# A change to a kernel

A Trainium2 kernel in raw Bass. Each change is traced through the code before it is run; then its result is given, and at the end why.

## The inputs

From the reference program:

~~~python
D_MODEL = 1024
BATCH = 1
SEQ = 512
DEPTH = 1
DEC_BATCH = 8
DEC_SEQ = 4
PAST_LEN = 2048
PAGE_SIZE = 128
D_MIX = D_MODEL
NSA_WIDTH = D_MIX // 2
GM_WIDTH = D_MIX - NSA_WIDTH
HEAD_DIM = 64
N_HEADS = NSA_WIDTH // HEAD_DIM
N_KV = 2
HPG = N_HEADS // N_KV
KV_WIDTH = N_KV * HEAD_DIM
L_BLK = 64
N_SEL = 16
WINDOW = 512
WIN_QBLK = 128
SEL_QBLK = 16
CMP_HIDDEN = 2 * HEAD_DIM
GM_DIM = 64
GM_GROUPS = GM_WIDTH // GM_DIM
CHUNK = 128
N_EGROUPS = 4
EXPERTS_PER_GROUP = 4
N_EXPERTS = N_EGROUPS * EXPERTS_PER_GROUP
TOP_K = 2
EXPERT_HIDDEN = 512
N_PROJ = NSA_WIDTH + 6 * KV_WIDTH + 3 * N_HEADS + 2 * GM_WIDTH
EPS = 1e-6
NEG_INF = -1e30
kernel_name = 'hymba_gmlp_nsa_hmoe_step'
~~~

The reference program's inputs, by name, type and shape:

~~~text
x_prompt: float32 [1, 512, 1024]
x_sample: float32 [8, 4, 1024]
cache_cmp_kv: float32 [1, 160, 128, 2, 2, 64]
cache_sel_kv: float32 [1, 160, 128, 2, 2, 64]
state_win_kv: float32 [1, 8, 512, 2, 2, 64]
page_table: int32 [8, 16]
norm1_g: float32 [1, 1024]
w_in: float32 [1, 1024, 2328]
pe_cmp: float32 [1, 2, 64, 64]
w_cmp1: float32 [1, 2, 4096, 128]
w_cmp2: float32 [1, 2, 128, 64]
gm_ln_g: float32 [1, 8, 64]
gm_ln_b: float32 [1, 8, 64]
w_spatial: float32 [1, 8, 128, 128]
b_spatial: float32 [1, 8, 128]
out_norm_g: float32 [1, 1024]
w_out: float32 [1, 1024, 1024]
norm2_g: float32 [1, 1024]
w_router_group: float32 [1, 1024, 4]
b_router_group: float32 [1, 4]
w_router_expert: float32 [1, 1024, 16]
b_router_expert: float32 [1, 16]
w_gate_e: float32 [1, 16, 1024, 512]
w_up_e: float32 [1, 16, 1024, 512]
w_down_e: float32 [1, 16, 512, 1024]
final_norm_g: float32 [1024]
~~~

## The kernel

This version passes the check below. Parts that the changes do not touch are left out, as marked.

~~~python
from contextlib import ExitStack
import numpy as np
import concourse.bass as bass
from concourse import mybir
F32 = mybir.dt.float32
I32 = mybir.dt.int32
U32 = mybir.dt.uint32
ALU = mybir.AluOpType
ACT = mybir.ActivationFunctionType
AX = mybir.AxisListType.X
P = 128
D = 1024
KD = D // P
SEQ = 512
NB, NT = 8, 4
NS = NB * NT
TOK = SEQ + NS
PT = SEQ // P
TILES = PT + 1
ROWS = [P] * PT + [NS]
# ... lines 21 to 24 left out
PBLK = SEQ // L
# ... lines 26 to 30 left out
CUT = [(1816, 2328), (1304, 1816), (0, 512), (512, 1024), (1024, 1304)]
BLK_V, BLK_U, BLK_Q, BLK_KC, BLK_KW = range(5)
WIN_SLOT = (4, 5, 4, 5, 4)
# ... lines 34 to 37 left out
FE = EH // P
CAP = 128
PASSES = -(-TOK // CAP)
EPS = 1e-6
# ... lines 42 to 45 left out
SLOT = 4096
CURW = NS
SELW = PAST + CURW
WINW = WIN + CURW
C_ID, C_ONE, C_TRI, C_HS = 0, 128, 256, 384
# ... lines 51 to 59 left out
C_IE = C_WS + NS
# ... lines 61 to 68 left out
def constants():
# ... lines 70 to 79 left out
    for hf in range(2):
        token = (hf * HALF + b) * NT + t
        for r in range(P):
            c[token[r], C_SG + hf * P + r] = 1
            c[r, C_SO + (hf * H + head[r]) * NS + token[r]] = 1
# ... lines 85 to 96 left out
    q = np.arange(NS)
    c[:NS, C_WS:C_WS + NS] = (q[:, None] // NT == q // NT) & (q[:, None] <= q)
# ... lines 99 to 105 left out
    c[:, C_CU:C_CU + NS] = np.where(mine & (back >= 0), slope[:, None] * back, BIG)
    dist = now[:, None] - (PAST - WIN + np.arange(WIN))
    c[:, C_WB:C_WB + WIN] = np.where(dist <= WIN, slope[:, None] * dist, BIG)
    j = np.arange(SEQ)
    back = p[:, None] - (j[None, :] - (SEQ - P))
# ... lines 111 to 114 left out
def hybrid_layer(nc, t, o):
    scratch_h2 = nc.dram_tensor("h2_rows", (TOK, D), F32, kind="Internal").ap()
    scratch_y = nc.dram_tensor("expert_rows", (E * CAP, D), F32, kind="Internal").ap()
    scratch_z = nc.dram_tensor("more_expert_rows", (E * (PASSES - 1) * CAP, D), F32, kind="Internal").ap()
    with ExitStack() as ctx:
# ... lines 120 to 122 left out
        def sem(name):
            if name not in sems:
                sems[name] = ctx.enter_context(nc.semaphore(name))
            return sems[name]
        ring = sb("ring", [P, 6, SLOT])
        xr = sb("xr", [P, 5120])
        qT = sb("qT", [P, HPG, TOK])
        ksT = sb("ksT", [P, TOK])
        kwT = sb("kwT", [P, TOK])
# ... lines 132 to 135 left out
        work = sb("work", [P, 3072])
        cst = sb("cst", [P, C_ND])
        gates = sb("gates", [P, TILES, 24])
        qbd = sb("qbd", [P, NB, 32])
        kcs = sb("kcs", [P, NB * BLKS])
        kcp = sb("kcp", [P, G * PBLK])
        vcp = sb("vcp", [P, W])
        w2 = sb("w2", [P, 2, HD])
        pe = sb("pe", [P, 2, 32])
        peb = sb("peb", [P, 2])
        vec = sb("vec", [P, 2 * KD])
        pages = sb("pages", [1, P], I32)
        small = sb("small", [P, 160])
        osm = sb("osm", [P, 2, HD])
        rt = sb("rt", [P, 512])
        ints = sb("ints", [P, 96], I32)
        slot_tokens = qbd[:, :, :].rearrange("p b n -> p (b n)")[:, 0:PASSES * E].bitcast(I32)
        slot_row = kcs[:, 0:CAP]
        slot_row_i = kcs[:, P:P + CAP].bitcast(I32)
        in_slot = work[:, 0:2 * TILES * P].rearrange("p (i k n) -> p i k n", i=TILES, k=2)
        token_of = work[:, 1280:1440].rearrange("p (k i e) -> p k i e", k=2, i=TILES)
        def vcs(b):
            r = 32 + 32 * (b // HALF)
            return kvn[r:r + 32, PT, P * (b % HALF):P * (b % HALF) + P]
        pb = [ctx.enter_context(nc.psum_tensor(f"pb{i}", [P, 512], F32)) for i in range(8)]
        ident = cst[:, C_ID:C_ID + P]
        ones = cst[:, C_ONE:C_ONE + P]
        xT = xr[:, 0:KD * TOK].rearrange("p (k n) -> p k n", k=KD)
        sq = [(ugr, vnr)[k // 4][:, (k % 4) * TOK:(k % 4 + 1) * TOK] for k in range(KD)]
# ... lines 165 to 171 stand in the diff
        w1 = ring[:, 0:2, :].rearrange("p s (l h) -> p s l h", h=P)
        hc = work[:, 0:1024].rearrange("p (c n) -> p c n", c=2)
        xp = ring[:, 4, 0:1024].rearrange("p (i c l n) -> p c i l n", i=PT, c=2, l=32)
        stg = work[:, 2048:3072].rearrange("p (s n) -> p s n", s=2)
        stk = work[:, 2048:3072].rearrange("p (s n) -> p s n", s=4)
        hp = small[:, 0:32].rearrange("p (c n) -> p c n", c=2)
        hrep = small[:, 32:96]
        lng = tabs[:, 0:512]
        lnb = tabs[:, 512:1024]
        wst = tabs[:, 1024:2048].rearrange("p (g n) -> p g n", g=GM)
        lsq = tabs[:, 2048:2560]
        wss = tabs[0:NS, 2560:2816].rearrange("p (g n) -> p g n", g=GM)
        bst = tabs[:, 2816:2824]
        bss = tabs[0:NS, 2824:2832]
        lst = tabs[:, 2832:2872]
        psel = xr[:, 0:SELW]
        ptsel = xr[:, SELW:SELW + PAST].rearrange("p (c n) -> p c n", c=PAGES)
        pwin = xr[:, SELW + PAST:SELW + PAST + WINW]
        ptwin = work[:, 0:512].rearrange("p (c n) -> p c n", c=4)
        ptcs = work[0:32, 512:640]
        ptcw = work[0:32, 640:768]
        ptc = [work[32 * (hf + 1):32 * (hf + 2), 768:896] for hf in range(2)]
        rank = work[:, 1024:2048].rearrange("p (a b) -> p a b", a=BLKS)
        earlier = work[:, 2048:3072]
        prob = [xr[:, 1024 * k:1024 * (k + 1)].rearrange("p (g n) -> p g n", g=G) for k in range(3)]
        pts = [xr[:, 3072 + 1024 * k:4096 + 1024 * k].rearrange("p (g n) -> p g n", g=G) for k in range(2)]
        xc = rt[:, 224:352]
        alibi = tabs[:, :].rearrange("p (h n) -> p h n", h=H)
        pcT = rt[:, 0:128]
        oT = work[:, 2560:3072]
        mixT = [work[:, 1024 * k:1024 * (k + 1)].rearrange("p (c n) -> p c n", c=KD) for k in range(2)]
        x2 = xr[:, :].rearrange("p (i n) -> p i n", i=TILES)
# ... lines 204 to 206 left out
        wr = work[:, 2048:2208].rearrange("p (c n) -> p c n", c=KD)
        br = work[:, 2208:2228]
# ... lines 209 to 215 left out
        WG, WU, WD = (2, 5), (3, 0), (4, 1)
        yg = [ring[:, 2 + n // 4, 1024 * (n % 4):1024 * (n % 4 + 1)] for n in range(2 * TILES)]
        gf = ring[:, 5, 0:1024]
# ... lines 219 to 238 left out
            return slice(64 * g, 64 * g + 64)
        def load_pages(eng, first, count, table, dst, name, at_once):
            def turn(j):
                for k in range(at_once):
                    page = eng.value_load(pages[0:1, bass.ds(j + first + k, 1)], min_val=0, max_val=NPOOL - 1)
                    eng.dma_start(dst[:, bass.ds(j * 256 + k * 256, 256)],
                                  table[bass.ds(page, 1), :, :].rearrange("o p n -> (o p) n")
                                  ).then_inc(sem(name), 16)
            if count == at_once:
                turn(0)
            else:
                with eng.Fori(0, count // at_once) as m:
                    turn(m * at_once)
        LATE = 3 * TILES
        heads_at_once = (4, 2, 1, 1)
        groups = [(i, br_, range(h, h + heads_at_once[i])) for i in range(PT) for br_ in range(2)
                  for h in range(0, HPG, heads_at_once[i])]
        CHUNKS = [range(0, 6), range(6, 22)]
        units_before = [sum(G * len(hs) for _, _, hs in groups[:s]) for s in range(len(groups) + 1)]
        def pair_ended(s):
            i, br_, hs = groups[s]
            return 2 * i + br_ if hs[-1] == HPG - 1 else None
        block = ctx.enter_context(nc.Block())
        @block.sync
        def _(sp):
            def load(dst, src, name):
                sp.dma_start(dst, src).then_inc(sem(name), 16)
            def w_in(nb):
                a, b = CUT[nb]
# ... lines 268 to 278 stand in the diff
            load(ring[:, 0:2, :], t["w1"], "w1_in")
            sp.wait_ge(sem("pages_in"), 16)
            load_pages(sp, 0, PAGES, t["cmp_pages"], cmp_dst, "cmp_in_sp", 4)
            w_in(BLK_U)
            load(lng, t["ln_g"].to_broadcast([P, 512]), "gm_in")
            load(lnb, t["ln_b"].to_broadcast([P, 512]), "gm_in")
            load(tabs[:, 1024:2048], t["ws_t"], "gm_in")
            load(tabs[0:NS, 2560:2816], t["ws_s"], "gm_in")
            load(bst, t["bs_t"], "gm_in")
            load(bss, t["bs_s"], "gm_in")
            for s in range(1, 4):
                sp.wait_ge(sem("proj_done"), TILES * s)
                w_in(s + 1)
                sp.wait_ge(sem("cmp_mm"), 2 * s)
                first = 32 * s
                load_pages(sp, first, PAGES, t["cmp_pages"], cmp_dst, "cmp_in_sp", 4)
                if s == 3:
                    rest = 2 * PAGES - PAGES - LATE
                    load_pages(sp, first + 2 * PAGES - rest, rest, t["cmp_pages"],
                               cmp_dst[:, (2 * PAGES - rest) * 256:], "cmp_in_sp", rest)
            def selected(hf):
                for q in range(0, HALF, 2):
                    if hf == 0:
                        if q == 0:
                            sp.wait_ge(sem("cmp_mm"), 8)
                        else:
                            sp.wait_ge(sem("proj_done"), TILES * 4)
                    elif q == 0:
                        sp.wait_ge(sem("samp_pv"), 1)
                    load_pages(sp, PAGES * (hf * HALF + q), PAGES, t["sel_pages"], ring[:, SEL_SLOT[q], :],
                               "sel_in%d" % q, 4)
                    if q == 0:
                        load(ring[:, hf, :].rearrange("p (q n) -> p q n", q=HALF),
# ... lines 312 to 316 left out
            load(earlier, t["earlier"], "earlier_in")
            sp.wait_ge(sem("gm_done"), 1)
            load(tabs[:, :], t["alibi"], "alibi_in")
            selected(1)
            sp.wait_ge(sem("earlier_free"), 2)
            load(earlier, t["earlier"], "earlier_in")
            sp.wait_ge(sem("samp_pv"), 2)
            load(ring[:, 0:2, :].rearrange("p s n -> p (s n)").rearrange("p (k n) -> p k n", k=KD),
                 t["w_out"].rearrange("(k p) n -> p k n", p=P), "wout_in")
            sp.wait_ge(sem("attn_done"), 1)
            for i in range(TILES):
                load(x2[0:ROWS[i], i, :], t["x"][i * P:i * P + ROWS[i], :], "xnat_in")
            load(wr, t["w_router"], "router_in")
            load(br, t["b_router"].to_broadcast([P, 20]), "router_in")
            load(g2, t["g2"].to_broadcast([P, D]), "router_in")
# ... lines 332 to 335 left out
            def gate(e, n, par, turn):
                after(sp, "g_mm", n - 1)
                load(ring[:, WG[par], :], slab("w_gate", e), "wg_in%d" % par)
            def up(e, n, par, turn):
                after(sp, "u_mm", n - 1)
                load(ring[:, WU[par], :], slab("w_up", e), "wu_in%d" % par)
# ... lines 342 to 344 left out
            def down(e, n, par, turn):
                after(sp, "y_mm", 2 * n - 2)
                load(ring[:, WD[par], :], slab("w_down", e), "wd_in%d" % par)
            gate_up(0, 0, 0, 0)
            down(0, 0, 0, 0)
            gate(1, 1, 1, 0)
            sp.wait_ge(sem("out_mm"), 2 * TILES)
            up(1, 1, 1, 0)
            down(1, 1, 1, 0)
            gate_up(2, 2, 0, 1)
            with sp.Fori(1, E // 2 - 1) as m:
                gate_up(2 * m + 1, 2 * m + 1, 1, m)
                down(2 * m, 2 * m, 0, m)
                gate_up(2 * m + 2, 2 * m + 2, 0, m + 1)
                down(2 * m + 1, 2 * m + 1, 1, m)
            gate_up(E - 1, E - 1, 1, E // 2 - 1)
            down(E - 2, E - 2, 0, E // 2 - 1)
            down(E - 1, E - 1, 1, E // 2 - 1)
            sp.wait_ge(sem("flag_ready"), 1)
            more = sp.value_load(ints[0:1, 80:81], min_val=0, max_val=1)
            with sp.If(more != 0):
                with sp.Fori(1, PASSES) as b:
                    expert_units(b, gate_up, sp, down)
            sp.wait_ge(sem("y_all"), 1)
            load(gf, t["gf"].to_broadcast([P, D]), "gf_in")
            for i in range(TILES):
                sp.wait_ge(sem("out_ready"), i + 1)
                dst = o[0][i * P:(i + 1) * P, :] if i < PT else o[1]
                sp.dma_start(dst, yg[2 * i][0:ROWS[i], :]).then_inc(sem("stored"), 16)
            sp.wait_ge(sem("stored"), 16 * TILES)
        @block.tensor
# ... lines 376 to 389 stand in the diff
                te.wait_ge(sem("peb_ready"), 1)
            def compress(s):
                last = s == 3
                te.wait_ge(sem("cmp_in_sp"), 16 * (5 * PAGES - LATE if last else PAGES * (s + 1)))
                te.wait_ge(sem("cmp_in_po"), 16 * (3 * PAGES + LATE if last else PAGES * (s + 1)))
                if s >= 1:
                    te.wait_ge(sem("hc_ready"), 2 * s)
                count = 2 * PAGES
                if last:
                    te.wait_ge(sem("turn_out"), 2 * TILES)
                    count += PT
                raw = ring[:, 2:5, :].rearrange("p s n -> p (s n)")[:, 0:256 * count].rearrange(
                    "p (j c l n) -> p c l j n", j=count, c=2, l=32)
                for c in range(2):
                    for l in range(32):
                        ins = mm(pb[6 + c][:, 0:4 * count], w1[:, c, l, :], raw[:, c, l, :, :], l == 0, l == 31)
                    ins.then_inc(sem("cmp_mm"), 1)
            def compress_last():
                te.wait_ge(sem("hc_ready"), 8)
                te.wait_ge(sem("pcmp_h"), 2)
                hcv = hc.rearrange("p c (j g n) -> p c j g n", g=G, n=2)
                for g in range(G):
                    mm(pb[6][64 * g:64 * g + 64, 0:256], w2[:, 0, :], hcv[:, 0, :, g, :])
                for b in range(NB):
                    for g in range(G):
                        r = 32 * (b // HALF)
                        ins = mm(pb[7][r:r + 32, 128 * (b % HALF) + 64 * g:128 * (b % HALF) + 64 * g + 64],
                                 hc[:, 1, 64 * b + 32 * g:64 * b + 32 * g + 32], w2[:, 1, :])
                ins.then_inc(sem("comp_mm"), 1)
            turn = {BLK_Q: 4, BLK_KC: 3, BLK_KW: 1}
# ... lines 420 to 427 stand in the diff
                if i == PT:
                    cols = (b - a) // 4
                    for k in range(KD):
                        for j in range(4):
                            ins = mm(pb[n % 4][NS * j:NS * j + NS, 0:cols], xT[:, k, SEQ:TOK],
                                     wv[:, k, cols * j:cols * j + cols], k == 0, k == KD - 1)
# ... lines 434 to 439 stand in the diff
                nb, i = divmod(n, TILES)
                rows = ROWS[i]
                t = n - BLK_Q * TILES
                te.wait_ge(sem("proj_out"), n + 1)
                if t >= 2:
                    te.wait_ge(sem("turn_out"), t - 1)
                bank = pb[4 + t % 2]
                for m in range(turn[nb]):
                    if nb == BLK_Q:
                        src = stg[0:rows, n % 2, 128 * m:128 * m + 128]
                    elif nb == BLK_KC:
                        src = stk[0:rows, i % 4, 128 * m:128 * m + 128] if m < 2 else kvn[0:rows, i, 0:128]
                    else:
                        src = kvn[0:rows, i, 256:384]
                    ins = nc.tensor.transpose(bank[:, 128 * m:128 * m + rows], src, ident[0:rows, 0:rows])
                ins.then_inc(sem("turned"), 1)
            def block_of(nb):
                for n in range(nb * TILES, (nb + 1) * TILES):
                    project(n)
                    if nb >= BLK_Q and n % TILES:
# ... lines 460 to 474 stand in the diff
            compress(0)
            block_of(BLK_U)
            compress(1)
            block_of(BLK_Q)
            te.wait_ge(sem("proj_out"), 3 * TILES)
            te.wait_ge(sem("turn_out"), TILES)
            te.wait_ge(sem("vn_ready"), 1)
            te.wait_ge(sem("ws_ready"), 2)
            for g in range(GM):
                mm(pb[g // 2][:, 256 * (g % 2):256 * (g % 2) + 256], wst[:, g, :], vn[:, 0:PT, 64 * g:64 * g + 64])
                ins = mm(pb[4][0:NS, 64 * g:64 * g + 64], wss[:, g, :], vn[0:NS, PT, 64 * g:64 * g + 64])
            ins.then_inc(sem("gm_mm"), 1)
            compress(2)
            te.wait_ge(sem("gm_done"), 1)
            block_of(BLK_KC)
            compress(3)
            block_of(BLK_KW)
            compress_last()
            te.wait_ge(sem("turn_out"), 3 * TILES)
            te.wait_ge(sem("hrep_ready"), 1)
            te.wait_ge(sem("pcmp_h"), 2)
            for g in range(G):
                mm(pb[4][64 * g:64 * g + 64, 0:PBLK], w2[:, 0, :], hp[:, 0, PBLK * g:PBLK * (g + 1)])
            for half in range(2):
                ins = mm(pb[4][64 * half:64 * half + 64, 64:128], hrep, w2[:, 1, :])
            ins.then_inc(sem("pcomp_mm"), 1)
            def sampled(hf):
                te.wait_ge(sem("qbd_ready"), 1)
# ... lines 503 to 512 left out
                for r, b in quarter:
                    mm(pb[5][r, 64:96], qbd[:, b, :], kwT[:, SEQ:TOK])
                for r, b in quarter:
                    ins = mm(pb[5][r, 96:128], qbd[:, b, :], ksT[:, SEQ:TOK])
                ins.then_inc(sem("samp_scores"), 1)
                te.wait_ge(sem("wst_in%d" % hf), 16)
                for q in range(HALF):
                    mm(pb[4][32 * q:32 * q + 32, :], qbd[:, hf * HALF + q, :], ring[:, hf, 1024 * q:1024 * q + 512])
# ... lines 521 to 524 left out
                mm(pb[7][:, 32:64], cst[:, C_HS:C_HS + P], small[:, 96:128]).then_inc(sem("imp_mm"), 1)
                nc.tensor.transpose(pb[6][0:32, 0:128], small[:, 96:128], ident)
                for q in range(HALF):
                    te.wait_ge(sem("sel_in%d" % q), 16 * PAGES * (hf + 1))
                for m in range(4):
                    for q, (r, b) in enumerate(quarter):
                        kt = ring[:, SEL_SLOT[q], :].rearrange("p (j n) -> p j n", j=PAGES)
# ... lines 532 to 547 left out
                for m in range(4):
                    for q, (r, b) in enumerate(quarter):
                        at = 1024 * q + 512 + 128 * m
                        mm(pb[6][r, 256:384], ptwin[:, m, r], ring[:, hf, at:at + 128], m == 0, False)
# ... lines 552 to 554 left out
                for m in range(PAGES):
                    for q, (r, b) in enumerate(quarter):
                        mm(pb[6][r, 128:256], ptsel[:, m, r], ring[:, SEL_SLOT[q], 256 * m + 128:256 * m + 256],
# ... lines 558 to 655 left out
            for hh in range(H):
                for hf in range(2):
                    at = C_SO + (hf * H + hh) * NS
                    ins = mm(pb[0][0:NS, 64 * hh:64 * hh + 64], cst[:, at:at + NS], osm[:, hf, :], hf == 0, hf == 1)
# ... lines 660 to 670 left out
            wo = ring[:, 0:2, :].rearrange("p s n -> p (s n)").rearrange("p (k n) -> p k n", k=KD)
            def out_product(i):
                te.wait_ge(sem("mixT_ready"), 8 * (i + 1))
                te.wait_ge(sem("wout_in"), 16)
                if i == PT:
                    te.wait_ge(sem("x2_ready"), 2 * PT - 2)
                    for k in range(KD):
                        for q in range(4):
                            ins = mm(pb[4 + 2 * PT % 3][NS * q:NS * q + NS, 0:256], mixT[i % 2][:, k, 0:NS],
# ... lines 680 to 723 left out
            for j in range(PT):
                ins = mm(pb[6][:, E * (j + 1):TILES * E], ones, oh[:, j:j + 1, :].to_broadcast([P, PT - j, E]),
                         False, j == PT - 1)
            ins.then_inc(sem("pos_mm"), 1)
            for j in range(PT):
                mm(pb[7][:, 0:E], ones, oh[:, j, :], j == 0, False)
            mm(pb[7][:, 0:E], ones[0:NS, :], oh[0:NS, PT, :], False, True).then_inc(sem("pos_mm"), 1)
# ... lines 731 to 738 left out
            def gate_up(e, n, par, turn):
# ... lines 740 to 743 left out
                                              xe[par][0:CAP, P * k:P * k + P], ident[0:CAP, 0:CAP])
                ins.then_inc(sem("xt_mm"), 1)
                te.wait_ge(sem("xt_ready"), 2 * n + 2)
                after(te, "h_ready", n)
                for slots, bank, weights, done in ((WG, 2, "wg_in", "g_mm"), (WU, 3, "wu_in", "u_mm")):
                    te.wait_ge(sem(weights + "%d" % par), 16 * (turn + 1))
                    wv = ring[:, slots[par], :].rearrange("p (k f) -> p k f", k=KD)
                    for f in range(FE):
                        for k in range(KD):
                            ins = mm(pb[bank][:, CAP * f:CAP * f + CAP], wv[:, k, P * f:P * f + P],
                                     xeT[par][:, k, 0:CAP], k == 0, k == KD - 1)
                    ins.then_inc(sem(done), 1)
            def down(e, n, par, turn):
                te.wait_ge(sem("h_ready"), n + 1)
                te.wait_ge(sem("wd_in%d" % par), 16 * (turn + 1))
                after(te, "y_out", 2 * n)
                wv = ring[:, WD[par], :].rearrange("p (f n) -> p f n", f=FE)
                for c in range(2):
                    for f in range(FE):
                        ins = mm(pb[4 + c][0:CAP, :], he[par][:, f, 0:CAP], wv[:, f, W * c:W * c + W], f == 0, f == FE - 1)
                    ins.then_inc(sem("y_mm"), 1)
            expert_units(0, gate_up, te, down)
            te.wait_ge(sem("flag_ready"), 1)
            more = te.value_load(ints[0:1, 80:81], min_val=0, max_val=1)
            with te.If(more != 0):
                for b in range(1, PASSES):
                    slot_table(b)
                with te.Fori(1, PASSES) as b:
                    expert_units(b, gate_up, te, down)
# ... lines 773 to 783 stand in the diff
                    bank = pb[6 + c]
                    if c == 0:
                        A(hc[:, c, P * s:P * s + P], bank[:, 0:128], ACT.Gelu_apprx_tanh,
                          bias=peb[:, c:c + 1]).then_inc(sem("hc_ready"), 1)
                        continue
                    for b in range(2):
                        at = P * s + 64 * b
                        ins = A(hc[:, c, at:at + 64].rearrange("p (g j n) -> p j g n", g=G, n=2),
                                bank[:, 64 * b:64 * b + 64].rearrange("p (j g n) -> p j g n", g=G, n=2),
                                ACT.Gelu_apprx_tanh, bias=peb[:, c:c + 1])
                    ins.then_inc(sem("hc_ready"), 1)
            def samples_projected(nb, n, bank):
                if nb == BLK_Q:
                    act.wait_ge(sem("turned"), PT - 1)
                elif nb == BLK_KC:
                    act.wait_ge(sem("turned"), TILES + 1)
                    act.wait_ge(sem("kvc_first"), 16)
                for j in range(4):
                    r = slice(NS * j, NS * j + NS)
                    if nb <= BLK_U:
                        ins = A((vn, ug)[nb][0:NS, PT, P * j:P * j + P], bank[r, 0:P], ACT.Gelu_apprx_tanh,
                                scale=rtok[r, PT:TILES])
                    elif nb == BLK_Q:
                        g, h = j // 2, 2 * (j % 2)
                        ins = A(stg[0:NS, n % 2, :].rearrange("p (h g d) -> p g h d", h=HPG, g=G)[:, g, h:h + 2],
                                bank[r, 0:P].rearrange("p (h d) -> p h d", h=2), ACT.Copy, scale=rsq[r, PT:TILES])
                    elif nb == BLK_KC:
                        dst = stk[0:NS, 0, P * j:P * j + P] if j < 2 else kvn[0:NS, PT, P * (j - 2):P * (j - 1)]
                        ins = A(dst, bank[r, 0:P], ACT.Copy, scale=rtok[r, PT:TILES])
                    else:
                        keys = min(70 * j + 70, 256) - 70 * j
                        ins = A(kvn[0:NS, PT, 256 + 70 * j:256 + 70 * j + keys], bank[r, 0:keys], ACT.Copy,
                                scale=rtok[r, PT:TILES])
                        if j == 3:
                            ins = A(gates[0:NS, PT, :], bank[r, keys:70], ACT.Copy, scale=rtok[r, PT:TILES])
                ins.then_inc(sem("proj_out"), 1)
            def projected(n):
                nb, i = divmod(n, TILES)
# ... lines 822 to 824 left out
                if i == PT:
                    samples_projected(nb, n, bank)
                elif nb <= BLK_U:
                    A((vn, ug)[nb][0:rows, i, :], bank[0:rows, :], ACT.Gelu_apprx_tanh, scale=rtok[0:rows, i:i + 1]).then_inc(sem("proj_out"), 1)
                elif nb == BLK_Q:
                    if i >= 2:
                        act.wait_ge(sem("turned"), i - 1)
                    for g in range(G):
                        ins = A(stg[0:rows, n % 2, :].rearrange("p (h g d) -> p g h d", h=HPG, g=G)[:, g],
# ... lines 834 to 836 left out
                elif nb == BLK_KC:
                    if i == 0:
                        act.wait_ge(sem("turned"), TILES)
                    A(stk[0:rows, i % 4, :], bank[0:rows, 0:256], ACT.Copy, scale=rtok[0:rows, i:i + 1])
                    A(kvn[0:rows, i, 0:256], bank[0:rows, 256:512], ACT.Copy, scale=rtok[0:rows, i:i + 1]).then_inc(sem("proj_out"), 1)
                else:
                    A(kvn[0:rows, i, 256:512], bank[0:rows, 0:256], ACT.Copy, scale=rtok[0:rows, i:i + 1])
                    A(gates[0:rows, i, :], bank[0:rows, 256:280], ACT.Copy, scale=rtok[0:rows, i:i + 1]).then_inc(sem("proj_out"), 1)
            def block_of(nb):
                for n in range(nb * TILES, (nb + 1) * TILES):
                    projected(n)
            act.wait_ge(sem("rs_ready"), 1)
            block_of(BLK_V)
# ... lines 850 to 855 left out
            act.wait_ge(sem("recip"), 2)
            A(lst, lst, ACT.Sqrt).then_inc(sem("rstd"), 1)
# ... lines 858 to 860 left out
            for i in range(TILES):
                A(ov[0:ROWS[i], i, :], ug[0:ROWS[i], i, :], ACT.Square,
# ... lines 863 to 865 left out
            for c in range(2):
                A(hp[:, c, :].rearrange("p (g i b) -> p i g b", g=G, i=PT),
# ... lines 868 to 872 left out
            A(gates[:, :, :], gates[:, :, :], ACT.Exp, scale=-1.0).then_inc(sem("gate_exp"), 1)
# ... lines 874 to 877 left out
            def sampled(hf):
                act.wait_ge(sem("samp_biased"), 3 * hf + 1)
                A(small[:, 96:128], small[:, 96:128], ACT.Exp, scale=-1.0, bias=small[:, 128:129],
                  accum_out=small[:, 131:132]).then_inc(sem("pc_exp"), 1)
                act.wait_ge(sem("samp_biased"), 3 * hf + 2)
                A(pwin, pwin, ACT.Exp, scale=-1.0, bias=small[:, 130:131],
                  accum_out=small[:, 133:134]).then_inc(sem("pw_ready"), 1)
# ... lines 885 to 889 left out
                A(psel, psel, ACT.Exp, scale=-1.0, bias=small[:, 129:130],
                  accum_out=small[:, 132:133]).then_inc(sem("ps_ready"), 1)
            def compressed_exp(c):
                act.wait_ge(sem("pcx_ready"), c + 1)
                A(xc, xc, ACT.Exp, scale=-1.0).then_inc(sem("pce_ready"), 1)
# ... lines 895 to 898 left out
            def exponentials(s):
# ... lines 900 to 905 left out
                for h in hs:
                    for g in range(G):
# ... lines 908 to 910 left out
                        A(v, v, ACT.Exp, scale=-1.0, bias=rt[:, 160 + u % 32:161 + u % 32],
# ... lines 912 to 941 left out
            for i in range(TILES):
                if i == PT:
                    act.wait_ge(sem("osamp_mm"), 1)
                    nc.scalar.copy(ov[0:NS, PT, :], pb[0][0:NS, :]).then_inc(sem("osamp_out"), 1)
                    act.wait_ge(sem("osamp_out"), 1)
                act.wait_ge(sem("mix_sq"), TILES + i)
                A(work[0:ROWS[i], 2560:3072], ov[0:ROWS[i], i, :], ACT.Square,
                  accum_out=rt[0:ROWS[i], 367 + i:368 + i]).then_inc(sem("mix_sq"), 1)
            act.wait_ge(sem("recip"), 3)
            A(rt[:, 362:372], rt[:, 362:372], ACT.Sqrt).then_inc(sem("rstd"), 1)
            def mixed(i):
# ... lines 953 to 955 left out
                for k in range(KD):
                    A(mixT[i % 2][:, k, 0:ROWS[i]], pb[k // 4][:, P * (k % 4):P * (k % 4) + ROWS[i]],
                      ACT.Copy, scale=vec[:, KD + k:KD + k + 1]).then_inc(sem("mixT_ready"), 1)
            def norm_of(i):
                for n in range(2):
                    act.wait_ge(sem("x2_ready"), 2 * i + n + 1)
                    after(act, "x2_sq", 2 * i + n)
                    A(work[0:ROWS[i], 2560:3072], x2[0:ROWS[i], i, W * n:W * n + W], ACT.Square,
                      accum_out=small[0:ROWS[i], 16 + 2 * i + n:17 + 2 * i + n]).then_inc(sem("x2_sq"), 1)
                act.wait_ge(sem("recip"), 4 + i)
                A(small[:, 48 + i:49 + i], small[:, 48 + i:49 + i], ACT.Sqrt).then_inc(sem("rstd"), 1)
# ... lines 967 to 979 left out
            A(rt[:, 220:240], rt[:, 220:240], ACT.Exp).then_inc(sem("rt_exp"), 1)
            act.wait_ge(sem("rt_shifted"), 2)
            A(rt[:, 260:265], rt[:, 260:265], ACT.Exp).then_inc(sem("rt_exp"), 1)
            def turn_silu(e, n, par, turn):
# ... lines 984 to 989 left out
                A(sg[par][:, :, 0:CAP], pb[2][:, 0:FE * CAP].rearrange("p (f n) -> p f n", f=FE), ACT.Silu).then_inc(sem("silu"), 1)
# ... lines 991 to 993 left out
                nc.scalar.copy(ye[par][0:CAP, 0:512], pb[4][0:CAP, :]).then_inc(sem("y_out"), 1)
            expert_units(0, turn_silu, act, y_out)
            act.wait_ge(sem("flag_ready"), 1)
            more = act.value_load(ints[0:1, 80:81], min_val=0, max_val=1)
            with act.If(more != 0):
                with act.Fori(1, PASSES) as b:
                    expert_units(b, turn_silu, act, y_out)
            for i in range(TILES + 1):
                if i < TILES:
                    act.wait_ge(sem("x3_ready"), i + 1)
                    A(yg[2 * i + 1][0:ROWS[i], :], x2[0:ROWS[i], i, :], ACT.Square,
                      accum_out=small[0:ROWS[i], 32 + i:33 + i]).then_inc(sem("x3_sq"), 1)
                if i >= 1:
                    act.wait_ge(sem("recip"), 3 + TILES + i)
                    A(small[:, 31 + i:32 + i], small[:, 31 + i:32 + i], ACT.Sqrt).then_inc(sem("rstd"), 1)
        @block.vector
        def _(dve):
            V = nc.vector
            chain = [0]
            def link(ins):
                chain[0] += 1
                ins.then_inc(sem("dve_step"), 1)
                dve.wait_ge(sem("dve_step"), chain[0])
            V.memset(gates[:, :, :], 0.0).then_inc(sem("gates_zero"), 1)
            link(V.memset(qbd[:, :, :], 0.0))
            link(V.memset(rt[:, :], 0.0))
            link(V.memset(small[:, :], 1.0))
            dve.wait_ge(sem("g1_in"), 16)
# ... lines 1022 to 1034 stand in the diff
            dve.wait_ge(sem("w1_in"), 16)
            for l in range(32):
                for c in range(2):
                    if l == 0:
                        ins = V.tensor_scalar(pacc[:, c, :], w1[:, c, l, :], pe[:, c, l:l + 1], None, ALU.mult)
                    else:
                        ins = V.scalar_tensor_tensor(out=pacc[:, c, :], in0=w1[:, c, l, :], scalar=pe[:, c, l:l + 1],
                                                     in1=pacc[:, c, :], op0=ALU.mult, op1=ALU.add)
                link(ins)
            dve.sem_inc(sem("pacc_ready"), 1)
            def turned(t):
                nb, i = divmod(t + BLK_Q * TILES, TILES)
                rows = ROWS[i]
                dve.wait_ge(sem("turned"), t + 1)
                bank = pb[4 + t % 2]
                if nb == BLK_Q:
                    ins = V.tensor_copy(qT[:, :, i * P:i * P + rows],
                                        bank[:, :].rearrange("p (h n) -> p h n", h=HPG)[:, :, 0:rows])
                elif nb == BLK_KC:
                    if i < PT:
                        for c in range(2):
                            src = bank[:, 128 * c:128 * c + 128].rearrange("p (b l q) -> p q l b", b=2, q=2)
                            for g in range(G):
                                for q in range(2):
                                    V.tensor_copy(xp[64 * q:64 * q + 64, c, i, :, 2 * g:2 * g + 2],
                                                  src[64 * g:64 * g + 64, q, :, :])
                    ins = V.tensor_copy(ksT[:, i * P:i * P + rows], bank[:, 256:256 + rows])
                else:
                    ins = V.tensor_copy(kwT[:, i * P:i * P + rows], bank[:, 128 * 0:rows])
                ins.then_inc(sem("turn_out"), 1)
                if t == TILES - 1:
                    dve.wait_ge(sem("turn_out"), TILES)
                    for g in range(G):
                        ins = V.tensor_copy(
                            qbd[64 * g:64 * g + 64, :, 16 * g:16 * g + 16].rearrange("p b (h n) -> p b h n", h=HPG),
                            qT[64 * g:64 * g + 64, :, SEQ:TOK].rearrange("p h (b n) -> p b h n", b=NB))
                        ins.then_inc(sem("qbd_part"), 1)
                    dve.wait_ge(sem("qbd_part"), 2)
                    dve.sem_inc(sem("qbd_ready"), 1)
            dve.wait_ge(sem("gm_in"), 96)
            dve.wait_ge(sem("cst_in"), 16)
            link(V.memset(lst, 1.0))
            for i in range(TILES):
# ... lines 1078 to 1080 left out
                mean, var = small[0:rows, 136:144], lst[0:rows, 8 * i:8 * i + 8]
# ... lines 1082 to 1087 left out
            link(V.tensor_scalar(lst, lst, 1.0 / HD, EPS, ALU.mult, ALU.add))
            V.reciprocal(lst, lst).then_inc(sem("recip"), 1)
            V.tensor_tensor(wst, wst, cst[:, C_TRI:C_TRI + P][:, None, :].to_broadcast([P, GM, P]), ALU.mult
                            ).then_inc(sem("ws_ready"), 1)
            V.tensor_tensor(wss, wss, cst[0:NS, C_WS:C_WS + NS][:, None, :].to_broadcast([NS, GM, NS]), ALU.mult
                            ).then_inc(sem("ws_ready"), 1)
            dve.wait_ge(sem("rstd"), 2)
# ... lines 1095 to 1101 left out
            dve.sem_inc(sem("vn_ready"), 1)
# ... lines 1103 to 1106 left out
            for g in range(GM):
# ... lines 1108 to 1110 left out
                u = ug[0:NS, PT, 64 * g:64 * g + 64]
                ins = V.scalar_tensor_tensor(out=u, in0=pb[4][0:NS, 64 * g:64 * g + 64], scalar=bss[:, g:g + 1], in1=u,
# ... lines 1113 to 1115 left out
            dve.sem_inc(sem("gm_done"), 1)
# ... lines 1117 to 1131 left out
            link(V.tensor_copy(small[:, 96:160], pb[4][:, 64:128]))
            V.tensor_tensor(vcp[:, :].rearrange("p (h d) -> p h d", h=H),
                            small[:, 96:160][:, None, :].to_broadcast([P, H, HD]),
# ... lines 1135 to 1139 left out
            link(V.reciprocal(gall, gall))
            dve.sem_inc(sem("gate_ready"), 1)
            dve.sem_inc(sem("earlier_free"), 1)
            mc, ms, mw = (small[:, 128 + k:129 + k] for k in range(3))
            lc, ls, lw = (small[:, 131 + k:132 + k] for k in range(3))
            m2 = small[:, 134:135]
            gr = small[:, 136:139]
            pc = small[:, 96:128]
            def ttr(out, a, b, acc):
                return V.tensor_tensor_reduce(out, a, b, 1.0, 3.0e38, ALU.add, ALU.min, acc)
            def sampled(hf):
                cur = small[:, 0:32]
# ... lines 1152 to 1162 left out
                m3 = small[:, 135:136]
                link(ttr(psel[:, PAST:SELW], pb[5][:, 96:128], cur, m3))
                t24 = small[:, 32:56]
# ... lines 1166 to 1168 left out
                link(V.reciprocal(lc, lc))
                V.tensor_scalar(pc, pc, lc, None, ALU.mult).then_inc(sem("pc_norm"), 1)
                imp = small[:, 56:88]
# ... lines 1172 to 1197 left out
                link(V.reciprocal(small[:, 132:134], small[:, 132:134]))
                link(V.tensor_tensor(gr[:, 1:3], gr[:, 1:3], small[:, 132:134], ALU.mult))
# ... lines 1200 to 1209 left out
            def bias(s):
# ... lines 1211 to 1216 left out
                for h in hs:
                    for g in range(G):
                        at = (h - hs[0]) * n
                        ttr(prob[s % 3][:, g, at:at + n], pb[2 * (s % 2) + g][:, at:at + n],
                            alibi[:, HPG * g + h, SEQ - n:SEQ], rt[:, 160 + u % 32:161 + u % 32]
# ... lines 1222 to 1231 left out
            mx, sm = small[:, 64:80], small[:, 80:96]
# ... lines 1233 to 1238 left out
            def compressed_probs(c):
                dve.wait_ge(sem("pce_ready"), c + 1)
                link(V.tensor_reduce(sm, x3, AX, ALU.add))
                link(V.reciprocal(sm, sm))
# ... lines 1243 to 1252 left out
            def combine(pair):
# ... lines 1254 to 1259 left out
                link(V.reciprocal(ri, rt[:, at:at + 8]))
                link(V.tensor_tensor(ri, ri, gates[:, i, 8 + 8 * b:16 + 8 * b], ALU.mult))
                dve.wait_ge(sem("o_turned"), pair + 1)
                scaled = work[:, 0:512]
# ... lines 1264 to 1286 left out
            dve.sem_inc(sem("earlier_free"), 1)
            sampled(1)
            prompt(1)
            link(V.memset(small[:, 0:64], 1.0))
            dve.sem_inc(sem("attn_done"), 1)
            dve.wait_ge(sem("mix_sq"), 2 * TILES)
            rs = rt[:, 362:372]
            link(V.tensor_scalar(rs, rs, 1.0 / W, EPS, ALU.mult, ALU.add))
            V.reciprocal(rs, rs).then_inc(sem("recip"), 1)
            dve.wait_ge(sem("rstd"), 3)
# ... lines 1297 to 1313 left out
            def residual(i):
                rows = ROWS[i]
                for n in range(2):
                    dve.wait_ge(sem("out_mm"), 2 * i + n + 1)
                    if i == PT:
                        for q in (2 * n, 2 * n + 1):
                            v = x2[0:NS, PT, 256 * q:256 * q + 256]
                            ins = V.tensor_tensor(v, pb[4 + 2 * PT % 3][NS * q:NS * q + NS, 0:256], v, ALU.add)
# ... lines 1322 to 1326 left out
                rs = small[:, 48 + i:49 + i]
                link(V.tensor_tensor(rs, small[:, 16 + 2 * i:17 + 2 * i], small[:, 17 + 2 * i:18 + 2 * i], ALU.add))
                link(V.tensor_scalar(rs, rs, 1.0 / D, EPS, ALU.mult, ALU.add))
                V.reciprocal(rs, rs).then_inc(sem("recip"), 1)
                dve.wait_ge(sem("rstd"), 4 + i)
# ... lines 1332 to 1369 left out
            le = work[:, 1600:1680].rearrange("p (i e) -> p i e", e=E)
            tmp16 = work[:, 1680:1760].rearrange("p (i e) -> p i e", e=E)
            prod = work[:, 1760:1920]
            off, tf = work[:, 1920:1930], work[:, 1930:1940]
# ... lines 1374 to 1411 left out
            link(V.reciprocal(gmax, gmax))
            link(V.tensor_scalar(w1c, ex2, 1.0, None, ALU.add))
            link(V.reciprocal(w1c, w1c))
# ... lines 1415 to 1470 left out
            def mean_square(i):
                dve.wait_ge(sem("x3_sq"), i + 1)
                rs = small[:, 32 + i:33 + i]
                link(V.tensor_scalar(rs, rs, 1.0 / D, EPS, ALU.mult, ALU.add))
                V.reciprocal(rs, rs).then_inc(sem("recip"), 1)
            def last_norm(i):
                rows = ROWS[i]
                dve.wait_ge(sem("rstd"), 4 + TILES + i)
                V.scalar_tensor_tensor(out=yg[2 * i][0:rows, :], in0=x2[0:rows, i, :], scalar=small[0:rows, 32 + i:33 + i],
# ... lines 1480 to 1488 left out
        def _(po):
# ... lines 1490 to 1492 left out
            cmp_dst = ring[:, 2:4, :].rearrange("p s n -> p (s n)")
            po.wait_ge(sem("pages_in"), 16)
# ... lines 1495 to 1498 left out
            po.dma_start(o[8], vn[0:NS, PT, :]).then_inc(sem("gmv_out"), 16)
# ... lines 1500 to 1508 left out
            load_pages(po, PAGES, PAGES, t["sel_pages"], ring[:, SEL_SLOT[1], :], "sel_in1", 4)
            po.wait_ge(sem("proj_done"), 5 * TILES)
            load_pages(po, 3 * PAGES, PAGES, t["sel_pages"], ring[:, SEL_SLOT[3], :], "sel_in3", 4)
# ... lines 1512 to 1519 left out
            for q in (1, 3):
                load_pages(po, PAGES * (HALF + q), PAGES, t["sel_pages"], ring[:, SEL_SLOT[q], :], "sel_in%d" % q, 4)
# ... lines 1522 to 1534 left out
            last_token = po.to_reg(TOK - 1)
# ... lines 1536 to 1597 left out
            po.sem_inc(sem("y_all"), 1)
# ... lines 1599 to 1603 left out
def _layouts(inp):
    def a(name):
        return np.asarray(inp[name])
    x = np.concatenate([a("x_prompt")[0], a("x_sample").reshape(NS, D)], 0)
# ... lines 1608 to 1613 left out
    return {
        "x": x,
        "xT": x.T.reshape(KD, P, TOK).transpose(1, 0, 2).reshape(P, KD * TOK),
        "pages": a("page_table").astype(np.int32).reshape(1, P),
# ... lines 1618 to 1621 left out
        "g1": a("norm1_g")[0].reshape(KD, P).T, "gout": a("out_norm_g")[0].reshape(KD, P).T,
# ... lines 1623 to 1627 left out
        "ws_s": np.tile(ws[:, :NT, :NT].transpose(2, 0, 1), (NB, 1, NB)).reshape(NS, GM * NS),
        "bs_t": a("b_spatial")[0].T, "bs_s": np.tile(a("b_spatial")[0][:, :NT].T, (NB, 1)),
        "w_in": a("w_in")[0], "w_out": a("w_out")[0],
# ... lines 1631 to 1633 left out
        "g2": a("norm2_g")[0].reshape(1, D), "gf": a("final_norm_g").reshape(1, D),
        "w_gate": a("w_gate_e")[0].reshape(E, KD, P, EH).transpose(0, 2, 1, 3).reshape(E, P, SLOT),
        "w_up": a("w_up_e")[0].reshape(E, KD, P, EH).transpose(0, 2, 1, 3).reshape(E, P, SLOT),
        "w_down": a("w_down_e")[0].reshape(E, FE, P, D).transpose(0, 2, 1, 3).reshape(E, P, SLOT),
    }
_OUTS = [(SEQ, D), (NS, D)] + [(SEQ, 256), (NS, 256)] * 3 + [(NS, 512)]
_SHAPES = [(1, SEQ, D), (NB, NT, D)] + [(1, 1, SEQ, 2, G, HD), (1, NB, NT, 2, G, HD)] * 3 + [(1, NB, NT, GM, HD)]
# ... lines 1641 to 1655 left out
~~~

## The check

Each version is built for the chip and then run in the instruction-level simulator with its race detector on. The run must end, and the outputs must be finite and agree with the reference within bounds. A version can fail by a data race, a semaphore race, a deadlock, NaN or inf, wrong values, a read of memory that it has not written, or a refusal by the build. The simulator fills memory that was never written with NaN and refuses most reads of bytes that still belong to an earlier tile.

## Change 1, to the kernel above

~~~diff
--- before.py
+++ after.py
@@ -165,7 +165,6 @@
         ug = ugr[:, :].rearrange("p (i n) -> p i n", i=TILES)
         vn = vnr[:, :].rearrange("p (i n) -> p i n", i=TILES)
         ov = vn
-        rb = work[0:1, 2048:2048 + TOK]
         rtok = rt[:, 352:352 + TILES]
         rsq = rt[:, 357:357 + TILES]
         pacc = work[:, 0:256].rearrange("p (c n) -> p c n", c=2)
@@ -268,11 +267,14 @@
                 dst = ring[:, WIN_SLOT[nb], WIN_AT[nb]:WIN_AT[nb] + KD * (b - a)].rearrange("p (k n) -> p k n", k=KD)
                 load(dst, t["w_in"][:, a:b].rearrange("(k p) n -> p k n", p=P), "win_in%d" % (nb % 2))
             cmp_dst = ring[:, 2:4, :].rearrange("p s n -> p (s n)")
-            load(xr[:, 0:KD * TOK], t["xT"], "x_in")
+            load(vec[:, 0:KD], t["g1"], "g1_in")
+            a, b = CUT[BLK_V]
+            wv = ring[:, WIN_SLOT[BLK_V], 0:KD * (b - a)].rearrange("p (k n) -> p k n", k=KD)
+            for h in range(0, KD, KD // 2):
+                load(xr[:, h * TOK:(h + KD // 2) * TOK], t["xT"][:, h * TOK:(h + KD // 2) * TOK], "x_in%d" % (h > 0))
+                load(wv[:, h:h + KD // 2, :], t["w_in"][h * P:(h + KD // 2) * P, a:b].rearrange("(k p) n -> p k n", p=P), "wv_in%d" % (h > 0))
+            load(pages[:, :], t["pages"], "pages_in")
             load(cst[:, :], t["consts"], "cst_in")
-            load(pages[:, :], t["pages"], "pages_in")
-            load(vec[:, 0:KD], t["g1"], "g1_in")
-            w_in(BLK_V)
             load(vec[:, KD:2 * KD], t["gout"], "pe_in")
             load(pe[:, :, :], t["pe"], "pe_in")
             load(w2[:, :, :], t["w2"], "pe_in")
@@ -376,14 +378,9 @@
         def _(te):
             def mm(out, lhsT, rhs, start=True, stop=True):
                 return nc.tensor.matmul(out, lhsT, rhs, start=start, stop=stop)
-            te.wait_ge(sem("cst_in"), 16)
-            for k in range(KD):
-                te.wait_ge(sem("sq_ready"), k + 1)
-                for n in range(2):
-                    ins = mm(pb[4 + n][:, 0:272], ones, sq[k][:, 272 * n:272 * (n + 1)], k == 0, k == KD - 1)
-            ins.then_inc(sem("ss_mm"), 1)
             def position_bias():
                 te.wait_ge(sem("pacc_ready"), 1)
+                te.wait_ge(sem("cst_in"), 16)
                 for c in range(2):
                     ins = mm(pb[7][:, c:c + 1], pacc[:, c, :], ones[:, 0:1])
                 ins.then_inc(sem("peb_mm"), 1)
@@ -420,8 +417,8 @@
             def project(n):
                 nb, i = divmod(n, TILES)
                 a, b = CUT[nb]
-                if i == 0:
-                    te.wait_ge(sem("win_in%d" % (nb % 2)), 16 * (nb // 2 + 1))
+                if i == 0 and nb != BLK_V:
+                    te.wait_ge(sem("win_in%d" % (nb % 2)), 16 * (nb // 2 + nb % 2))
                 if n >= 4:
                     te.wait_ge(sem("proj_out"), n - 3)
                 wv = ring[:, WIN_SLOT[nb], WIN_AT[nb]:WIN_AT[nb] + KD * (b - a)].rearrange("p (k n) -> p k n", k=KD)
@@ -434,6 +431,9 @@
                     ins.then_inc(sem("proj_done"), 1)
                     return
                 for k in range(KD):
+                    if n == 0:
+                        te.wait_ge(sem("xg_ready"), k + 1)
+                        te.wait_ge(sem("wv_in%d" % (k >= KD // 2)), 16)
                     ins = mm(pb[n % 4][:, 0:b - a], xT[:, k, i * P:i * P + P], wv[:, k, :], k == 0, k == KD - 1)
                 ins.then_inc(sem("proj_done"), 1)
             def turned(n):
@@ -460,15 +460,15 @@
                         turned(n - 1)
                 if nb >= BLK_Q:
                     turned(n)
-            te.wait_ge(sem("xg_ready"), KD)
             project(0)
-            te.wait_ge(sem("rstd"), 1)
+            project(1)
+            te.wait_ge(sem("ss_ready"), 1)
             for i in range(PT):
-                mm(pb[6][:, i:i + 1], rb[:, P * i:P * i + P], ones[0:1, 0:1])
+                mm(pb[6][:, i:i + 1], sq[0][:, P * i:P * i + P], small[:, 0:1])
             for j in range(4):
-                ins = mm(pb[6][NS * j:NS * j + NS, PT:TILES], rb[:, SEQ:TOK], ones[0:1, 0:1])
+                ins = mm(pb[6][NS * j:NS * j + NS, PT:TILES], sq[0][:, SEQ:TOK], small[:, 0:1])
             ins.then_inc(sem("rs_mm"), 1)
-            for n in range(1, TILES):
+            for n in range(2, TILES):
                 project(n)
             position_bias()
             te.wait_ge(sem("rs_ready"), 1)
@@ -773,11 +773,12 @@
         @block.scalar
         def _(act):
             A = nc.scalar.activation
-            act.wait_ge(sem("x_in"), 16)
             for k in range(KD):
+                if k % (KD // 2) == 0:
+                    act.wait_ge(sem("x_in%d" % (k > 0)), 16)
                 A(sq[k], xT[:, k, :], ACT.Square).then_inc(sem("sq_ready"), 1)
             act.wait_ge(sem("recip"), 1)
-            A(rb, rb, ACT.Sqrt).then_inc(sem("rstd"), 1)
+            A(rtok, rtok, ACT.Sqrt).then_inc(sem("rstd"), 1)
             def compress(s):
                 for c in range(2):
                     act.wait_ge(sem("cmp_mm"), 2 * s + c + 1)
@@ -1022,13 +1023,13 @@
             for k in range(KD):
                 dve.wait_ge(sem("sq_ready"), k + 1)
                 V.tensor_scalar(xT[:, k, :], xT[:, k, :], vec[:, k:k + 1], None, ALU.mult).then_inc(sem("xg_ready"), 1)
-            dve.wait_ge(sem("ss_mm"), 1)
-            for n in range(2):
-                link(V.tensor_scalar(rb[:, 272 * n:272 * n + 272], pb[4 + n][0:1, 0:272], 1.0 / D, EPS, ALU.mult, ALU.add))
-            V.reciprocal(rb, rb).then_inc(sem("recip"), 1)
+            for k in range(1, KD):
+                link(V.tensor_tensor(sq[0], sq[0], sq[k], ALU.add))
+            dve.sem_inc(sem("ss_ready"), 1)
             dve.wait_ge(sem("rs_mm"), 1)
-            link(V.tensor_copy(rtok[:, 0:PT], pb[6][:, 0:PT]))
-            link(V.tensor_copy(rtok[:, PT:TILES], pb[6][:, PT:TILES]))
+            link(V.tensor_scalar(rtok, pb[6][:, 0:TILES], 1.0 / D, EPS, ALU.mult, ALU.add))
+            V.reciprocal(rtok, rtok).then_inc(sem("recip"), 1)
+            dve.wait_ge(sem("rstd"), 1)
             link(V.tensor_scalar(rsq, rtok, -(HD ** -0.5), None, ALU.mult))
             dve.sem_inc(sem("rs_ready"), 1)
             dve.wait_ge(sem("pe_in"), 48)
~~~

### Trace

1. The diff, in order.
 - `rb` (work row 0, columns 2048:2592) is removed.
 - sync: `g1` loads first. `xT` and the V weights load in two halves on `x_in0`, `x_in1`, `wv_in0`, `wv_in1`. `pages` and then `cst` follow, and `w_in(BLK_V)` goes.
 - tensor: the sum of squares with `ones` into pb[4] and pb[5] goes, with its `cst_in` and `sq_ready` waits and `ss_mm`. `position_bias` gains a `cst_in` wait.
 - `project`: new `win_in` thresholds, and per-k waits for n == 0.
 - tensor prologue: project(0), project(1), `ss_ready`, then pb[6] from `sq[0]` and `small[:, 0:1]`.
 - scalar: split `x_in` waits; Sqrt on `rtok`.
 - vector: seven adds into `sq[0]`, `ss_ready`, then scale, reciprocal, `rstd` wait and `rsq`.

2. Load halves. KD = 8, so h takes 0 and 4. `"x_in%d" % (h > 0)` gives x_in0 and x_in1. Columns are 0:2176 and 2176:4352, within xr's 5120. The weight rows are 0:512 and 512:1024, which rearrange to k 0..3 and 4..7 of `wv[:, h:h+4, :]`. The source AP has the partition first and four k blocks of 512 columns. Each of the four semaphores has one DMA, so 16 means that the whole transfer landed, as the Trainium skill's DMA page requires.

3. Does the destination match what the PE reads? The load uses `ring[:, WIN_SLOT[BLK_V], 0:4096]`, while `project` reads from `WIN_AT[nb]`, whose definition is left out. CUT[0] is 1816:2328, so KD*(b-a) = 4096 = SLOT. The passing code's full-width view `WIN_AT[0]:WIN_AT[0]+4096` fits a slot only at offset 0. The addresses agree. The local `a, b` in the sync body do not touch `w_in`, which assigns its own.

4. `win_in` counts. Loads through `w_in` are now nb = 1, 2, 3, 4. On win_in1: nb 1 gives 16, nb 3 gives 32. On win_in0: nb 2 gives 16, nb 4 gives 32. The wait `16 * (nb // 2 + nb % 2)` yields 1→16, 2→16, 3→32, 4→32. All match. Each later load still follows `sp.wait_ge(sem("proj_done"), TILES * s)`, so two unwaited transfers do not share a count: win_in0's second load (nb 4) is issued after proj_done 15, which needs block 2 projected, and that waited for 16.

5. project(0). For k = 0 the PE waits `xg_ready` 1 and `wv_in0`; k = 3 waits xg_ready 4 and wv_in0; k = 4 waits 5 and `wv_in1`; k = 7 waits 8 and wv_in1. `nb != BLK_V` skips the old wait. Tiles 1 to 4 read the same weights and all of xT after these waits on the same queue, including the i == PT branch, which returns before the new lines but in this block runs only as n = 4.

6. The square and gain path. ACT waits `x_in0` at k = 0 and `x_in1` at k = 4. It squares xT and increments `sq_ready`. DVE waits k+1, then multiplies xT[:, k] in place. The read precedes the write, and the DMA landing is ordered through ACT. `g1_in` is still waited at 16. The squares are taken before the gain, as the norm needs.

7. The adds. After the loop DVE has waited sq_ready 8, so all eight squares are complete. For k = 1..7, `link(V.tensor_tensor(sq[0], sq[0], sq[k], ALU.add))`. The skill's Vector page says that a DRAIN does not make a same-engine read-after-write safe. Here `link` waits `dve_step` after each add, so the chain is ordered. Both inputs start at partition 0, so the quadrant hang does not arise. sq[0] is ugr columns 0:544; sq[4..7] are in vnr. No overlap with xT.

8. `ss_ready` is a plain `sem_inc`, which could fire before an engine instruction completes. The last add's completion is waited by `link` immediately before it, so the increment is sound. The same holds for the memset of `small` to 1.0, linked long before. Does anything change small[:, 0] before the PE reads it? DVE goes straight to `dve.wait_ge(sem("rs_mm"), 1)`, and ACT's visible write of `hp` comes much later.

9. Matmul values. For i = 0..3, lhsT = sq[0][:, 128i:128i+128] with K = 128, M = 128, and rhs is a [128,1] column of ones. The output partition m gets the sum over partitions for token 128i+m. With the eight k blocks already added, that is the sum over all 1024 features. For j = 0..3 the samples' 32 tokens go to partitions 32j..32j+31, column 4. Every element of pb[6][:, 0:5] is written. Each later `start` clears bits but not data, so columns 0 to 3 survive the column 4 writes. fp32 operands, one bank, 32-aligned output: legal.

10. Scaling on DVE. `tensor_scalar(rtok, pb[6][:, 0:TILES], 1.0 / D, EPS, mult, add)` uses rt[:, 352:357], one PSUM input, after `rs_mm`. It is linked, then `reciprocal` increments recip to 1. ACT waits recip 1, takes Sqrt in place, and increments rstd to 1. DVE waits rstd 1 and computes rsq in rt[:, 357:362], linked, then `rs_ready`. ACT's first use of `rtok` as scale follows its wait on rs_ready, which lies after its own Sqrt's completion. The result is 1/sqrt(mean+EPS), as before. The second rounds, `recip` 2 and `rstd` 2, keep their counts.

11. Could the PE and DVE collide in bank 6? While DVE reads pb[6], the PE runs project(2), (3) into pb[2], pb[3], and position_bias into pb[7]. `te.wait_ge(sem("rs_ready"), 1)` stands before `compress(0)`, the next writer of pb[6].

12. Deadlock check. project(0) and (1) need no `proj_out`. project(4) needs proj_out 1 from ACT, which needs rs_ready, which needs rs_mm, issued before project(2). position_bias waits `pacc_ready`, which DVE reaches after rs_ready; its loads do not depend on the PE's position bias. No cycle.

13. Reuse of the squares. ACT writes vn (over sq[4..7]) and ug (over sq[0..3]) only after rs_ready. That is behind the DVE links and behind the PE's rs_mm, which covers the matmuls' reads of sq[0]. Ordered.

14. The removed `cst_in` wait. `ones` is first used in `position_bias`, with the new wait in front, and `ident` only in later transposes on the same queue. DVE has its own `cst_in` wait before C_TRI and C_WS. The lost writes to pb[4] and pb[5] leave no gap: the first Q transposes fill 4×128 columns of each bank over 128 partitions before broader reads.

15. Leftovers. No visible line uses `rb`, `ss_mm` or plain `x_in`. Hidden lines cannot be checked. Net semaphores rise by three; a total cannot be formed from the printed parts. No SBUF is added.

16. The riskiest new access is the PE's read of `sq[0]` and `small[:, 0:1]`. It is closed by `te.wait_ge(sem("ss_ready"), 1)` behind the linked adds and memset. No fault was found, so the forecast is that the version passes.

Verdict before the run: it passes the check (chance of passing: 93 in 100).

### Result

The version passed the check. It also gave the right result on a Trainium2 chip.

## Why change 1 passed

A near version failed with a semaphore race:

~~~text
SemaphoreRace: Activation (I-4509) waits for semaphore $101 x_in >= 16, which can be met by SP (I-53) (incremented it to 16) and also by SP (I-55) (incremented it to 32): on hardware the wait may pass after either.
~~~

From that version to this one:

~~~diff
--- before.py
+++ after.py
@@ -272,6 +272,6 @@
             wv = ring[:, WIN_SLOT[BLK_V], 0:KD * (b - a)].rearrange("p (k n) -> p k n", k=KD)
             for h in range(0, KD, KD // 2):
-                load(xr[:, h * TOK:(h + KD // 2) * TOK], t["xT"][:, h * TOK:(h + KD // 2) * TOK], "x_in")
-                load(wv[:, h:h + KD // 2, :], t["w_in"][h * P:(h + KD // 2) * P, a:b].rearrange("(k p) n -> p k n", p=P), "wv_in")
+                load(xr[:, h * TOK:(h + KD // 2) * TOK], t["xT"][:, h * TOK:(h + KD // 2) * TOK], "x_in%d" % (h > 0))
+                load(wv[:, h:h + KD // 2, :], t["w_in"][h * P:(h + KD // 2) * P, a:b].rearrange("(k p) n -> p k n", p=P), "wv_in%d" % (h > 0))
             load(pages[:, :], t["pages"], "pages_in")
             load(cst[:, :], t["consts"], "cst_in")
@@ -434,5 +434,5 @@
                     if n == 0:
                         te.wait_ge(sem("xg_ready"), k + 1)
-                        te.wait_ge(sem("wv_in"), 16 * (k // (KD // 2) + 1))
+                        te.wait_ge(sem("wv_in%d" % (k >= KD // 2)), 16)
                     ins = mm(pb[n % 4][:, 0:b - a], xT[:, k, i * P:i * P + P], wv[:, k, :], k == 0, k == KD - 1)
                 ins.then_inc(sem("proj_done"), 1)
@@ -776,5 +776,5 @@
             for k in range(KD):
                 if k % (KD // 2) == 0:
-                    act.wait_ge(sem("x_in"), 16 * (k // (KD // 2) + 1))
+                    act.wait_ge(sem("x_in%d" % (k > 0)), 16)
                 A(sq[k], xT[:, k, :], ACT.Square).then_inc(sem("sq_ready"), 1)
             act.wait_ge(sem("recip"), 1)
~~~

The change splits the opening loads in halves: two `xT` DMAs and two weight DMAs, all issued by SP with no wait between them. The easiest break is the consumer's wait on a half. The loads use `"x_in%d" % (h > 0)` and `"wv_in%d" % (h > 0)`, so each semaphore has one DMA, and a count of 16 can only mean that this half has landed. ACT waits `sem("x_in%d" % (k > 0))` at k = 0 and 4; the PE waits `sem("wv_in%d" % (k >= KD // 2))`.

The near version put both halves on one `x_in`. Its message says Activation's wait for `x_in >= 16` can be met by SP (I-53) or by SP (I-55); these are likely the first and second `xT` halves. The rule comes from the message, and the Trainium skill's page on DMA supports it: a DMA's engines finish independently, so with two DMAs in flight on one semaphore, early increments of the second can fill the count of the first. `wv_in` had the same form, but the message does not name it.

The sum-of-squares chain holds as well: `link` waits after every add, `ss_ready` follows the last, and `rstd` guards `rsq`. The run of this version passed in the simulator and on the chip.

The trace in hindsight. The forecast was right, and step 2 decided it: "Each of the four semaphores has one DMA". Steps 7 to 10 close the new arithmetic.

Step 11 is false in "the PE runs project(2), (3) into pb[2], pb[3], and position_bias into pb[7]". `position_bias` cannot run during DVE's read of pb[6]: it follows project(4), which waits `proj_out` 1, which ACT gives only after `rs_ready`; `pacc_ready` comes later too. The bank conclusion stands.

Step 3 rests on the left-out `WIN_AT`, inferred from 4096 columns filling a slot; the pass settles that doubt. Step 15 could not form a semaphore total, though its net rise of three recounts correctly (five new, two gone); the build accepted it.

To carry over. When one load is split into several DMAs that are in flight together, check that each part a consumer waits for separately has its own semaphore; a threshold of 16 on a shared one does not identify the first part.
